# A change to a kernel

A Trainium2 kernel in raw Bass. Each change is traced through the code before it is run; then its result is given, and at the end why.

## The inputs

From the reference program:

~~~python
D_MODEL = 1024
BATCH = 1
SEQ = 256
DEPTH = 2
GRID_W = 64
CTX_LEN = 256
N_MIXERS = 3
N_MOD = 9
D_FF = 2816
MACARON_W = 0.5
NORM_EPS = 1e-6
NEG_INF = -1e9
DA_HEADS = 8
DA_HEAD_DIM = 64
DA_Q_BLOCK = 128
ROPE_BASE = 10000.0
ROPE_PAIRS = DA_HEAD_DIM // 4
NA_HEADS = 16
NA_HEAD_DIM = D_MODEL // NA_HEADS
NA_ROWS = 8
NA_COLS = 16
RW_HEAD = 64
RW_HEADS = D_MODEL // RW_HEAD
RW_DECAY_LORA = 64
RW_AAA_LORA = 64
RW_GATE_LORA = 160
RW_LN_EPS = 64e-5
HEAD_DIM = 64
N_EVEN = (DEPTH + 1) // 2
N_ODD = DEPTH // 2
D_FF_2 = ((8 * D_MODEL // 3 + 255) // 256) * 256
POOL_WINDOWS = (2, 4, 8, 16)
POOL_GROUPS = len(POOL_WINDOWS)
POOL_WIDTH = D_MODEL // 4
POOL_GC = POOL_WIDTH // POOL_GROUPS
ATTN_Q_HEADS = (3 * D_MODEL // 4) // HEAD_DIM
ATTN_KV_HEADS = ATTN_Q_HEADS // 3
GQA_GROUP = ATTN_Q_HEADS // ATTN_KV_HEADS
WINDOW = 128
ATTN_BLOCK = 128
ROPE_THETA = 10000.0
EVEN_IN = POOL_WIDTH + (ATTN_Q_HEADS + 2 * ATTN_KV_HEADS) * HEAD_DIM
CONV_CH = D_MODEL // 2
def setup_inputs(seed=0):
    out = dict(first_inputs(seed))
    for name, value in second_inputs(seed + 1).items():
        if name != "x":
            out[name + "_2"] = value
    return out
def setup_inputs(seed=0):
    import zlib
    import numpy as np
    out = dict(_drawn_inputs(seed))
    spreads = {}
    factors = {'na_rpb': 4.749,
     'ev_sink_2': 8.0,
     'cv_dw_b_2': 7.066,
     'cv_ln_g_2': 4.908,
     'cv_ln_b_2': 28.35,
     'ssm_conv_b_2': 3.985,
     'ssm_D_2': 6.189,
     'ssm_norm_w_2': 5.143}
    for name, (base, spread) in spreads.items():
        noise = np.random.default_rng([zlib.crc32(name.encode()), seed]).standard_normal(out[name].shape)
        drawn = base * np.exp(spread * noise) if base else spread * noise
        out[name] = jnp.asarray(drawn.astype(out[name].dtype))
    for name, factor in factors.items():
        out[name] = (out[name] * factor).astype(out[name].dtype)
    return out
~~~

## The kernel

This version passes the check below. Parts that the changes do not touch are left out, as marked.

~~~python
from contextlib import ExitStack
import numpy as np
import concourse.bass as bass
from concourse import mybir
F32 = mybir.dt.float32
F32R = mybir.dt.float32r
BF16 = mybir.dt.bfloat16
ACT = mybir.ActivationFunctionType
ALU = mybir.AluOpType
AX_X = mybir.AxisListType.X
P = 128
D = 1024
KT = D // P
SEQ = 256
BOTH = 2 * SEQ
# ... lines 16 to 19 left out
HD = 64
CHUNK = 2 * P
COLS = KT * CHUNK
# ... lines 23 to 26 left out
CONV_K = 31
SSM_H, SSM_G = 16, 4
# ... lines 29 to 35 left out
EV_HEADS = [0, 3, 1, 4, 2, 5, 6, 9, 7, 10, 8, 11]
# ... lines 37 to 107 left out
def build_program(nc, t, out):
    plan = weight_plan()
    slot_cols, first, count_of, source = [], {}, {}, []
    for name, src, row, n, cols in plan:
# ... lines 112 to 119 left out
    for n, (g, layer, m, kt, conds) in enumerate(ada):
# ... lines 121 to 123 left out
    with ExitStack() as ctx:
# ... lines 125 to 133 left out
        def sem(name):
            return ctx.enter_context(nc.semaphore(name))
# ... lines 136 to 150 left out
        A = place("pre_scale", [P, 6, 2, KT], F32)
        B = place("pre_shift", [P, 6, 2, KT], F32)
# ... lines 153 to 182 left out
        pairs = [ctx.enter_context(nc.psum_tensor(f"banks{2 * n}{2 * n + 1}", [P, 2, 512], F32)) for n in range(4)]
        bank = [pairs[n // 2][:, n % 2] for n in range(8)]
# ... lines 185 to 194 left out
        w_used = sem("w_used")
# ... lines 196 to 245 left out
        def w_high(g):
            return lead_hi[lead_of[g]] if g in lead_of else whi[:, ring_pos[g] % RING]
        def w_rest(g):
            return lead_lo[lead_of[g]] if g in lead_of else wlo[:, ring_pos[g] % RING]
# ... lines 250 to 287 left out
        def three(ps, hi_a, hi_b, lo_a, lo_b, first_, last_):
            nc.tensor.matmul(ps, hi_a, hi_b, start=first_, stop=False)
            nc.tensor.matmul(ps, hi_a, lo_b, start=False, stop=False)
            return nc.tensor.matmul(ps, lo_a, hi_b, start=False, stop=last_)
# ... lines 292 to 416 left out
        def post_square(s, c, tt, half, wait_taken=False):
# ... lines 418 to 529 left out
        def first_normed_act(tt):
# ... lines 531 to 533 left out
            for half in range(2):
                act.activation(normed(e)[:, HALF[half]], h[:, tt, HALF[half]], ACT.Identity,
                               scale=pre_col[:, 4, e:e + 1]).then_inc(xn_ready, 1)
# ... lines 537 to 550 left out
        def part_act(s, c, tt):
            act = nc.scalar
            e = pre_event(s, c, tt)
            cols = slice(tt * P, (tt + 1) * P)
# ... lines 555 to 568 left out
        def part_dve(s, c, tt):
            dve = nc.vector
            e = pre_event(s, c, tt)
            cols = slice(tt * P, (tt + 1) * P)
# ... lines 573 to 580 left out
        def first_part_act(half):
# ... lines 582 to 584 left out
            for k in range(4):
                kt = 4 * half + k
                ins = act.activation(first_cols(0)[:, kt], turned(0, 0, 0, half)[:, k], ACT.Identity,
                                     scale=A[:, 0, 0, kt:kt + 1], bias=B[:, 0, 0, kt:kt + 1])
# ... lines 589 to 602 left out
        def first_part_dve(half):
            dve = nc.vector
            for tt in range(2):
                kts, cols = slice(4 * half, 4 * half + 4), slice(tt * P, (tt + 1) * P)
                dve.wait_ge(uhi_ready, 2 * half + tt + 1)
                dve.tensor_tensor(u[:, 0, 1, kts, cols], first_cols(tt)[:, kts],
                                  u[:, 0, 0, kts, cols].bitcast(F32), ALU.subtract).then_inc(u_ready, 1)
# ... lines 610 to 629 left out
        def ffn_in_pe(s, c):
            pe = nc.tensor
            g0, b0 = first[f"in{s}{'xc'[c]}"], gates_before(s, c)
            def half_of(f, half, tt):
# ... lines 634 to 644 left out
                cols = slice(tt * P, (tt + 1) * P)
                ps, hi, lo = bank[in_bank(s, f, tt)], w_high(g), w_rest(g)
# ... lines 647 to 659 left out
                if tt == 1:
                    ins.then_inc(w_used, 1)
# ... lines 662 to 681 left out
        def turn_gate(s, c, f):
# ... lines 683 to 688 left out
            ps = bank[4 + f % 2]
# ... lines 690 to 694 left out
        def silu_act(s, c, f, tt):
# ... lines 696 to 699 left out
            else:
                act.wait_ge(w_used, slot_in(s, c, f, 1) + 1)
# ... lines 702 to 725 left out
        def out_pe(s, c, acts_hi, acts_lo, ready=None, after=None):
# ... lines 727 to 729 left out
            def slot(j, tt):
# ... lines 731 to 740 left out
                if tt == 1:
                    ins.then_inc(w_used, 1)
# ... lines 743 to 755 left out
        def ffn_out_pe(s, c):
# ... lines 757 to 767 left out
            def after(j):
# ... lines 769 to 891 left out
        proj_taken = sem("proj_taken")
        const_landed = sem("const_landed")
        rot_ready = sem("rot_ready")
        rope_done = sem("rope_done")
# ... lines 896 to 906 left out
        def region():
            where = [mix_at]
            def put(name, shape, dt=F32):
                size = (int(np.prod(shape[1:])) * 4 + 31) // 32 * 32
                where[0] += size
                assert where[0] <= mix_end, (name, where[0], mix_end)
                return place(name, shape, dt, offset=where[0] - size)
# ... lines 914 to 922 left out
        class Projection:
            def __init__(self, s, seg, kinds):
                self.s, self.g0, self.kinds = s, first[seg], kinds
                self.base = total["taken"]
# ... lines 927 to 932 stand in the diff
                kind, who = self.kinds[c][0], self.kinds[c][1]
                await_rest(pe, g)
                for m in tiles:
                    e = 2 * c + m
                    if kind == "f":
                        for stream in (0, 1) if who == "b" else (0,):
                            await_u(pe, self.s, stream, 0)
# ... lines 940 to 966 stand in the diff
            for j in range(count_of[f"out{s}{'xc'[c]}"]):
                highs(split_upto(s, c, j))
                if c:
# ... lines 970 to 1026 left out
        def ctx_pe(s, c):
            if c == 1:
                turn_pe(s, 1, 0)
            if c == 2:
# ... lines 1031 to 1037 stand in the diff
                total["item"] += len(items)
                total["copy"] += self.copies * len(items)
                if sinks:
                    total["sum"] += 2 * len(items)
# ... lines 1042 to 1047 stand in the diff
                if self.copies == 2:
                    return bank[5 + j][:, kt * P:(kt + 1) * P]
                return bank[5 + i % 2][:, j * SEQ + kt * P:j * SEQ + (kt + 1) * P]
            def out_bank(self, i):
                return bank[4 + i % 2 * 3][:, 0:P]
            def pe(self):
                pe = nc.tensor
                n = len(self.items)
                for i in range(n + 3):
                    if i < n:
                        it = self.items[i]
                        if "ready" in it:
                            pe.wait_ge(*it["ready"])
# ... lines 1061 to 1067 stand in the diff
                        t_ = i - 2
                        pe.wait_ge(att_p, self.n0 + t_ + 1)
                        if t_ >= 1 and self.copies == 2:
                            pe.wait_ge(att_pt, self.c0 + 2 * t_)
                        if t_ >= 2 and self.copies == 1:
                            pe.wait_ge(att_pt, self.c0 + t_ - 1)
                        for j in range(2):
                            for kt in range(self.keys // P):
                                ins = pe.transpose(self.turned(t_, j, kt),
                                                   self.exps(t_)[:, j, kt * P:(kt + 1) * P], ident[:])
                        ins.then_inc(att_turned, 1)
                    if i >= 3:
                        t_, it = i - 3, self.items[i - 3]
# ... lines 1081 to 1091 left out
            def act(self):
# ... lines 1093 to 1095 left out
                for i in range(n + 3):
                    if 2 <= i < n + 2:
# ... lines 1098 to 1101 left out
                        if self.copies == 2:
                            for j in range(2):
                                act.activation(attn_pt[:, t_ % 2, j], bank[5 + j].rearrange("p (k q) -> p k q", q=P),
                                               ACT.Copy).then_inc(att_pt, 1)
                        else:
                            act.activation(attn_pt[:, t_ % 2, :, 0:nk],
                                           bank[5 + t_ % 2].rearrange("p (j k q) -> p j k q", j=2, q=P), ACT.Copy)\
                                .then_inc(att_pt, 1)
                    if i < n:
                        if i >= 2:
# ... lines 1112 to 1118 stand in the diff
                            for j in range(2):
                                head = self.items[i]["head"] + j
                                act.activation(sink_e[:, 2 * i + j:2 * i + j + 1], pcol("sink", head, head + 1), ACT.Exp,
                                               bias=self.col(self.LEAST, i, j)).then_inc(att_sum, 1)
                    if i >= 3:
                        t_, it = i - 3, self.items[i - 3]
                        act.wait_ge(att_pv, self.n0 + t_ + 1)
                        act.activation(it["out"][0], self.out_bank(t_), ACT.Copy).then_inc(att_high, 1)
            def dve(self):
                dve = nc.vector
                n = len(self.items)
                for i in range(n + 4):
# ... lines 1131 to 1137 stand in the diff
                        for j in range(2):
                            least = minus_sink[:, it["head"] + j:it["head"] + j + 1] if self.sinks else \
                                self.col(self.LEAST_CTX, i, j, at=32)
                            part = scores[:, j, 0:SEQ]
                            dve.tensor_tensor_reduce(part, part, it["bias"][j], 1.0, least, ALU.add, ALU.min,
# ... lines 1143 to 1155 left out
                    if i >= 4:
                        t_, it = i - 4, self.items[i - 4]
# ... lines 1158 to 1169 left out
        def rope_pe(r0, t_, m, src, rot, taken):
            pe = nc.tensor
            pe.wait_ge(proj_taken, taken)
# ... lines 1173 to 1184 left out
        class DiffAttention:
            def __init__(self, s=1):
                put = region()
                self.s = s
                self.qk = put("da_qk", [P, 16, BOTH])
                self.v = put("da_v", [P, 4, D])
                self.o = put("da_o_tokens", [P, 4 * KT, P])
                self.rope = place("da_rope", [P, P + 2 * SEQ], F32, offset=mix_at + 77824)
                self.ohi = place("da_o_high", [P, KT, BOTH], F32R, offset=mix_at)
                self.olo = place("da_o_rest", [P, KT, BOTH], F32R, offset=mix_at + KT * BOTH * 4)
                self.proj = Projection(s, "v1x", ["tx"] * 4 + ["fb"] * 8 + ["tc"] * 4)
                self.r0 = total["rope"]
                total["rope"] += 16
                total["const"] += 1
                self.const = total["const"]
                items = []
                for hh in range(KT):
                    for qt in range(4):
                        k0 = 0 if qt < 2 else SEQ
                        keys = BOTH - k0
                        items.append({
                            "maps": [(self.qk[j * HD:(j + 1) * HD, hh, qt * P:(qt + 1) * P],
                                      self.qk[j * HD:(j + 1) * HD, 8 + hh, k0:BOTH]) for j in range(2)],
                            "keys": keys,
                            "v": [self.v[:, kt, hh * P:(hh + 1) * P] for kt in range(k0 // P, 4)]})
                self.items = items
                names = ["scored", "max", "exp", "probs", "turned", "copied", "pv", "taken", "mean", "root", "inverse",
                         "scaled", "o_turned", "high", "rest"]
                self.sem = {n: sem("da_" + n) for n in names}
            def loads(self, sp):
                sp.dma_start(self.rope[:], t["rope1"]).then_inc(const_landed, 16)
            def pe(self, pe):
# ... lines 1217 to 1225 left out
                pe.wait_ge(proj_taken, self.proj.base + self.proj.n)
                self.attend_pe()
            def out(self, pe):
# ... lines 1229 to 1234 left out
                def after(j):
# ... lines 1236 to 1239 left out
                out_pe(1, 0, tokens(self.ohi, 0), tokens(self.olo, 0),
                       ready=lambda k, tt: pe.wait_ge(self.sem["rest"], k + 1), after=turn_last)
                out_pe(1, 1, tokens(self.ohi, 1), tokens(self.olo, 1), after=after)
            def act(self, act):
                g0 = self.proj.g0
                for c in range(16):
                    ctx_act_squares(1, c)
                    highs(g0 + c + LEAD)
# ... lines 1248 to 1260 stand in the diff
                self.attend_act()
                self.root(1)
                for hh in range(4, KT):
                    self.high(hh)
            def dve(self, dve):
                g0 = self.proj.g0
# ... lines 1267 to 1303 left out
            def attend_pe(self):
                pe, S = nc.tensor, self.sem
                n = len(self.items)
                for i in range(n + 3):
                    if i < n:
                        it = self.items[i]
# ... lines 1310 to 1335 left out
            def attend_act(self):
                act, S = nc.scalar, self.sem
                n = len(self.items)
                for i in range(n + 3):
                    if 2 <= i < n + 2:
# ... lines 1341 to 1345 left out
                        act.activation(attn_pt1[:, t_ % 2, 0:nk],
                                       bank[6][:, 0:nk * P].rearrange("p (k q) -> p k q", q=P),
                                       ACT.Copy).then_inc(S["copied"], 1)
                    if i < n:
                        keys = self.items[i]["keys"]
# ... lines 1351 to 1372 left out
            def attend_dve(self):
                dve, S = nc.vector, self.sem
                n = len(self.items)
                for i in range(n + 2):
# ... lines 1377 to 1381 left out
                    if 1 <= i <= n:
                        t_ = i - 1
                        keys = self.items[t_]["keys"]
# ... lines 1385 to 1417 left out
            def scale(self, hh):
# ... lines 1419 to 1443 left out
        class Neighbourhood:
            def __init__(self, s=4):
                put = region()
                self.s = s
                self.q = put("na_q", [P, KT, SEQ])
                self.k = put("na_k", [P, KT, BOTH])
                self.v = put("na_v", [P, 4, D])
                self.bias = put("na_bias", [P, 2 * NA_H, SEQ])
                self.mask = put("na_mask", [P, SEQ])
                self.ohi, self.olo = u[:, 0, 0], u[:, 0, 1]
                self.proj = Projection(s, "v4x", ["tx"] * 4 + ["fx"] * 4 + ["fb"] * 4 + ["tc"] * 4)
                total["const"] += 2
                self.const = total["const"]
                self.masked = sem("na_bias_masked")
                items = []
                for pair in range(KT):
                    for qt in range(2):
                        cols = slice(qt * P, (qt + 1) * P)
                        both = (2 * pair, 2 * pair + 1)
                        items.append({
                            "q": [self.q[heads_in(hh), pair, cols] for hh in both],
                            "k": [self.k[heads_in(hh), pair, :] for hh in both],
                            "bias": [self.bias[:, 2 * hh + qt] for hh in both],
                            "v": [lambda kt, hh=hh: self.v[:, kt, hh * HD:(hh + 1) * HD] for hh in both],
                            "out": (self.ohi[:, pair, cols], self.olo[:, pair, cols])})
                self.att = Attention(items, BOTH)
# ... lines 1470 to 1477 left out
            def pe(self, pe):
# ... lines 1479 to 1481 left out
                pe.wait_ge(proj_taken, self.proj.base + self.proj.n)
                self.att.pe()
            def out(self, pe):
                out_pe(4, 0, lambda k, tt: self.ohi[:, k, tt * P:(tt + 1) * P],
                       lambda k, tt: self.olo[:, k, tt * P:(tt + 1) * P],
                       ready=lambda k, tt: pe.wait_ge(att_rest, self.att.n0 + 2 * k + 2))
            def act(self, act):
                g0 = self.proj.g0
                for c in range(16):
                    ctx_act_squares(4, c)
                    highs(g0 + c + LEAD)
# ... lines 1493 to 1507 stand in the diff
                for c in range(16):
                    ctx_dve_first(4, c)
                    rests(self.proj.g0 + c + LEAD)
                    ctx_dve(4, c)
                dve.wait_ge(self.masked, 2 * NA_H)
                self.att.dve()
        class Even:
# ... lines 1515 to 1522 stand in the diff
                self.pw = put("ev_pool_w", [P, 2 * HD])
                self.pooled = put("ev_pooled", [P, 2, SEQ])
                self.ohi = put("ev_o_high", [P, KT, SEQ], F32R)
                self.olo = put("ev_o_rest", [P, KT, SEQ], F32R)
                self.proj = Projection(s, "in7", ["tx"] * 2 + ["fx"] * 4)
                self.r0 = total["rope"]
                total["rope"] += 8
                total["const"] += 3
                self.const = total["const"]
                self.mixed, self.taken, self.done = sem("pool_mixed"), sem("pool_taken"), sem("pool_done")
                items = []
                for n in range(0, EV_QH, 2):
                    kvs = [EV_HEADS[n + j] // 3 for j in range(2)]
                    assert [kv % 2 for kv in kvs] == [0, 1]
                    for qt in range(2):
                        cols = slice(qt * P, (qt + 1) * P)
                        items.append({
                            "q": [self.q[heads_in(j), 2 + n // 2, cols] for j in range(2)],
                            "k": [self.q[heads_in(j), kvs[j] // 2, :] for j in range(2)],
                            "bias": [self.const_tile[:, qt * SEQ:(qt + 1) * SEQ]] * 2, "head": n,
# ... lines 1543 to 1549 stand in the diff
                    rope_pe(self.r0, t_, t_, self.q, self.rope[:, 0:P], self.proj.base + 4 + t_ + 1)
                if i == 0:
                    nc.tensor.wait_ge(proj_taken, self.proj.base + self.proj.n)
                if i == 2:
                    nc.tensor.wait_ge(rope_done, self.r0 + 8)
            def last_turns_dve(self, i):
# ... lines 1556 to 1564 left out
            def pe(self, pe):
                self.proj.pe_chunk(0, (0,))
                self.proj.pe_chunk(1, (0,))
                turn_pe(7, 0, 1)
                self.proj.pe_chunk(0, (1,))
                self.proj.pe_chunk(1, (1,))
                for c in range(1, 6):
                    if c > 1:
# ... lines 1573 to 1579 stand in the diff
                                m_w = self.const_tile[:, (2 + 2 * g + kt) * SEQ:(3 + 2 * g + kt) * SEQ]
                                ins = pe.matmul(bank[6 + g // 2][r, 0:SEQ], self.u[:, kt, g * HD:(g + 1) * HD], m_w,
                                                start=kt == 0, stop=kt == 1)
                            if g % 2:
# ... lines 1584 to 1594 left out
                pe.wait_ge(proj_taken, self.proj.base + self.proj.n - 2)
                pe.wait_ge(self.done, 4)
                self.att.pe()
            def out(self, pe):
                out_pe(7, 0, lambda k, tt: self.ohi[:, k, tt * P:(tt + 1) * P],
                       lambda k, tt: self.olo[:, k, tt * P:(tt + 1) * P],
                       ready=lambda k, tt: pe.wait_ge(att_rest, self.att.n0 + 2 * max(k - 1, 1)))
            def act(self, act):
                g0 = self.proj.g0
                load_table(ACT.Exp)
                for c in range(6):
# ... lines 1606 to 1618 stand in the diff
                            act.activation(self.pooled[:, n], bank[6 + n][:, 0:SEQ], ACT.Copy).then_inc(self.taken, 1)
                    if c == 3:
                        act.wait_ge(self.mixed, 3)
                        for n in range(2):
                            act.activation(self.ohi[:, n], bank[4 + n][:, 0:SEQ], ACT.Copy,
                                           scale=pcol("pool_scale", n, n + 1)).then_inc(self.taken, 1)
                self.att.act()
            def dve(self, dve):
                g0 = self.proj.g0
# ... lines 1628 to 1656 left out
        def attention_setup_act(act):
            act.wait_ge(lam_step, 1)
            act.activation(small[:, 6:8], small[:, 1:3], ACT.Exp).then_inc(lam_step, 1)
        lam_step = sem("lam_step")
        class Odd:
# ... lines 1662 to 1664 left out
            PRODUCTS = [*range(1, 18), *range(18, 40, 3), *range(43, 49)]
# ... lines 1666 to 1668 left out
            def __init__(self, s=10):
                put = region()
                self.s = s
                self.gp = put("od_glu_padded", [P, 4, SEQ + CONV_K - 1])
                self.g = put("od_glu", [P, 4, SEQ])
                self.xp_at = 4 * (4 * (SEQ + CONV_K - 1) + 4 * SEQ)
                self.xp = place("od_xbc_padded", [P, 16, SEQ + 3], F32, offset=mix_at + self.xp_at)
                put("od_xbc_padded_room", [P, 16, SEQ + 3])
                self.x = put("od_xbc", [P, 16, SEQ])
                self.x_at = self.xp_at + (16 * (SEQ + 3) * 4 + 31) // 32 * 32
                self.z = put("od_z", [P, KT, SEQ])
                self.sums = put("od_sums", [P, 2, 2, SEQ])
                self.tri = put("od_masks", [P, 2, SEQ])
                self.ohi = place("od_o_high", [P, 12, SEQ], F32R, offset=mix_at + self.xp_at)
                self.olo = place("od_o_rest", [P, 12, SEQ], F32R, offset=mix_at + self.x_at)
                self.sq = place("od_squares", [P, 2, BOTH], F32, offset=mix_at + 70400)
                self.dt = put("od_dt", [P, 6, 2 * 2 * SSM_H])
                self.ea = put("od_a", [P, 2 * SSM_H])
                self.cum = put("od_cum_parts", [P, 2 * SEQ], F32R)
                self.cols = put("od_cum_columns", [P, 2, 2, SSM_H])
                self.cut = put("od_cut", [P, 4, P], F32R)
                self.eye = put("od_eye", [P, P], F32R)
                self.pick = put("od_pick", [P, SSM_H], F32R)
                self.a3 = place("od_a_twice", [P, 2, 2, P], F32, offset=mix_at + 66720)
                self.xdt = [place("od_x_dt_forward", [P, 2, D], F32, offset=turned_at),
                            place("od_x_dt_backward", [P, 2, D], F32, offset=mix_at + self.xp_at + 4 * D)]
                self.cb = [place("od_cb_first", [P, 2, 2 * SEQ], F32, offset=u_at + 12 * SEQ * 4),
                           place("od_cb_last", [P, 2, 2 * SEQ], F32, offset=mix_at + self.xp_at + 12 * D)]
                self.yz = place("od_y", [P, KT, SEQ], F32, offset=turned_at + 2 * D * 4)
                self.prod = place("od_products", [P, 8, SEQ], F32, offset=turned_at + 2 * D * 4)
                self.seg = place("od_decays", [P, 2, 3 * SEQ], F32, offset=u_at)
                self.m = place("od_maps", [P, 2, 3 * SEQ], F32, offset=u_at + 6 * SEQ * 4)
                self.base = total["taken"]
                self.proj = Projection(s, "in10", ["fx"] * 4 + ["dx"] + ["fx"] * 12)
                self.proj.release = self.release
                total["const"] += 2
                self.const = total["const"]
                names = ["pads", "half_chunk", "sigmoid", "glu_tokens", "glu_turned", "glu", "product", "pool_tap", "glu_dve", "glu_pool", "conv_first", "dt_exp", "dt_u", "dt_log",
                         "a_exp", "a_room", "a_ready", "cum_ready", "cum_high", "cum_split", "cum_columns",
                         "tables", "picks", "conv", "x_done", "turned", "x_scaled", "cb", "cb_taken", "exponent", "decay", "maps_cut", "maps", "y_ps", "y_taken", "ln_sum", "ln_centred",
                         "ln_sq", "ln_var", "ln_root", "ln_scaled", "ln_act", "ln_hi", "ln_lo", "sq", "sq_used",
                         "root", "scaled", "hi", "lo"]
                self.sem = {n: sem("od_" + n) for n in names}
            def release(self, e):
                if e < 4:
                    return self.sem["glu_tokens"], e + 1
                return (self.sem["glu"], e // 2 + 1) if e < 8 else (proj_taken, self.base + e - 8 + 1)
            def first_pe(self, pe, c, tt, kts):
                g = self.proj.g0 + c
                tok = slice(tt * P, (tt + 1) * P)
# ... lines 1719 to 1722 left out
                for k in kts:
                    cols = slice(k * CHUNK, (k + 1) * CHUNK)
                    ins = three(bank[2 * c + tt][:, 0:CHUNK], u[:, 0, 0, k, tok], w_high(g)[:, cols], u[:, 0, 1, k, tok],
                                w_rest(g)[:, cols], k == 0, k == KT - 1)
                if kts[-1] == KT - 1:
                    ins.then_inc(w_used if tt else self.sem["half_chunk"], 1)
# ... lines 1729 to 1750 left out
            def pool_tap(self, pool, n, k):
                S = self.sem
                w, src = pcol("dw_w", n * CONV_K + k, n * CONV_K + k + 1), self.gp[:, n, k:k + SEQ]
                count = (n - 2) * CONV_K + k
# ... lines 1755 to 1761 left out
                else:
                    if count >= 2:
                        pool.wait_ge(S["glu_pool"], count - 1)
                    pool.tensor_scalar(tb[:, k % 2, 0:SEQ], src, w, None, ALU.mult).then_inc(S["pool_tap"], 1)
                    pool.wait_ge(S["pool_tap"], count - (n - 2) - sum(i < count for i in self.PRODUCTS))
                    term = tb[:, k % 2, 0:SEQ]
                pool.wait_ge(S["glu_pool"], count)
                pool.tensor_tensor(self.g[:, n], self.g[:, n], term, ALU.add).then_inc(S["glu_pool"], 1)
            def product(self, act, p):
                S, count = self.sem, self.PRODUCTS[p]
                n, k = 2 + count // CONV_K, count % CONV_K
                act.wait_ge(S["glu"], n + 1)
# ... lines 1774 to 1776 left out
                act.activation(self.prod[:, p % 8], src, ACT.Identity, scale=w).then_inc(S["product"], 1)
            def pool(self, pool):
                S = self.sem
                pool.wait_ge(w_used, self.proj.g0)
# ... lines 1781 to 1787 left out
                for n in (2, 3):
                    pool.wait_ge(S["glu"], n + 1)
# ... lines 1790 to 1804 left out
            def act(self, act):
                S, g0 = self.sem, self.proj.g0
# ... lines 1807 to 1810 left out
                for c in range(17):
                    highs(g0 + c + LEAD)
                    if c == 15:
                        act.wait_ge(S["cum_ready"], 1)
                        act.activation(self.cum[:], bank[7][:], ACT.Copy).then_inc(S["cum_high"], 1)
                    if 6 <= c < 14:
                        for idx in (2 * c - 12, 2 * c - 11):
                            act.wait_ge(proj_taken, self.base + 2 + idx + 1)
                            if idx >= 6:
                                act.wait_ge(S["conv"], 6 * (idx // 2 - 2))
                            act.activation(self.conv_sum(idx), self.xp[:, idx, 0:SEQ], ACT.Identity,
                                           scale=pcol("cw", idx * 4, idx * 4 + 1),
# ... lines 1823 to 1826 left out
                    if c < 2:
                        for tt in range(2):
                            if tt:
                                act.wait_ge(w_used, g0 + c + 1)
# ... lines 1831 to 1835 left out
                    act.wait_ge(w_used, g0 + c + 1)
# ... lines 1837 to 1841 left out
                    elif c == 4:
                        for m in range(2):
                            act.activation(self.dt[:, 0, 32 * m:32 * m + 32], bank[m][:, 0:2 * SSM_H], ACT.Copy)\
                                .then_inc(proj_taken, 1)
                    else:
                        for m in range(2):
# ... lines 1848 to 1854 left out
                            ins.then_inc(proj_taken, 1)
                    if c == 6:
                        act.wait_ge(S["dt_exp"], 1)
                        act.activation(self.dt[:, 1], self.dt[:, 1], ACT.Exp, scale=-1.0).then_inc(S["dt_exp"], 1)
                        act.activation(self.ea[:], pcol("a_log"), ACT.Exp).then_inc(S["a_exp"], 1)
# ... lines 1860 to 1863 left out
                    if c == 9:
                        act.wait_ge(const_landed, 16 * self.const)
                        act.activation(self.eye[:], ident[:], ACT.Copy).then_inc(S["tables"], 1)
                        act.activation(self.cut[:, 0:2].rearrange("p b n -> p (b n)"), self.tri[:, 0], ACT.Copy)\
                            .then_inc(S["tables"], 1)
                        act.activation(self.cut[:, 2], self.tri[:, 0, 0:P], ACT.Copy).then_inc(S["tables"], 1)
                        act.activation(self.cut[:, 3], self.tri[:, 1, P:SEQ], ACT.Copy).then_inc(S["tables"], 1)
                def cb_copy(g):
                    act.wait_ge(S["cb"], g + 1)
                    act.activation(self.cb[g // 2][:, g % 2], bank[2 + g % 2][:], ACT.Copy).then_inc(S["cb_taken"], 1)
# ... lines 1874 to 1880 left out
                for hh in range(SSM_H):
# ... lines 1882 to 1901 left out
                    if hh == 14:
                        for n in range(4):
# ... lines 1904 to 1907 left out
                            act.activation(self.ohi[:, n], self.g[:, n], ACT.Copy).then_inc(S["ln_hi"], 1)
# ... lines 1909 to 1913 left out
                for kt in range(KT):
                    act.wait_ge(S["scaled"], kt + 1)
                    act.activation(self.ohi[:, 4 + kt], self.yz[:, kt], ACT.Copy).then_inc(S["hi"], 1)
            def dve(self, dve):
                S, g0 = self.sem, self.proj.g0
                for c in range(17):
# ... lines 1920 to 1925 left out
                    if 1 <= c < 3:
                        dve.wait_ge(S["pads"], 4)
                        dve.wait_ge(S["glu_turned"], c)
                        dve.tensor_copy(self.gp[:, c - 1, CONV_K // 2:CONV_K // 2 + SEQ], bank[8 - c][:, 0:SEQ])\
                            .then_inc(S["glu"], 1)
                    if 2 <= c < 4:
                        dve.wait_ge(S["sigmoid"], c + 3)
                        dve.tensor_tensor(self.gp[:, c, CONV_K // 2:CONV_K // 2 + SEQ], bank[2 * c % 4][:, 0:SEQ],
                                          ta[:, c % 2, 0:SEQ], ALU.mult).then_inc(S["glu"], 1)
                        if c == 2:
                            dve.wait_ge(S["glu"], 2)
# ... lines 1937 to 1939 left out
                    if c == 5:
                        dve.wait_ge(proj_taken, self.base + 2)
                        for m in range(2):
                            cols = slice(32 * m, 32 * m + 32)
# ... lines 1944 to 2023 left out
            def maps(self, dve, hh):
# ... lines 2025 to 2030 left out
                wide = lambda ap: ap.rearrange("p (b n) -> p b n", n=SEQ)
# ... lines 2032 to 2053 left out
            def pe(self, pe):
# ... lines 2055 to 2075 left out
                pe.wait_ge(proj_taken, self.base + self.proj.n - 8)
# ... lines 2077 to 2192 left out
        def between_slots(sp, g):
# ... lines 2194 to 2205 left out
            if g in mixer_after:
                s = mixer_after[g]
                if s > 1:
                    sp.wait_ge(w_used, first["v4x" if s == 4 else f"in{s}"] + 2 * (s > 4))
# ... lines 2210 to 2355 left out
                    mixers[s].out(pe)
                else:
                    ffn_in_pe(s, 0)
                    ffn_out_pe(s, 0)
# ... lines 2360 to 2365 stand in the diff
def row_chunks(w):
    return w.reshape(-1, 2, P, D).transpose(0, 2, 1, 3).reshape(-1, P, 2 * D)
def col(v):
    return np.ascontiguousarray(v.reshape(-1, P).T)
def rows(v):
    return np.broadcast_to(v.reshape(1, -1), (P, v.size))
# ... lines 2372 to 2429 left out
def kernel(**inputs):
# ... lines 2431 to 2434 left out
    cat = np.concatenate
    hd = np.arange(HD)
    q_cols = cat([h * HD + hd for h in EV_HEADS])
    ev_in, ev_out = v["ev_w_in_2"][0], v["ev_w_out_2"][0]
    od_in = v["od_w_in_2"][0]
    glu = cat([od_in[:, c * 512 + n * P:c * 512 + (n + 1) * P] for n in range(4) for c in range(2)], axis=1)
    layers = [(0, 0), (0, 1), (1, 0), (1, 1)]
    ada = v["ada_w"]
    arrays = {
        "tokens": cat([v["x"][0], v["ctx"][0]]).reshape(4, P, D),
        "cond": np.stack([v["c"][0], v["c_ctx"]]),
        "w_ada": ada.transpose(0, 2, 1).reshape(2 * N_MOD * KT, P, D),
        "gain2": v["norm_w_2"].reshape(12, D),
        "w_ffn_in": cat([ffn_in_chunks(v["ffn_w_in"][a, b][:, :DFF], v["ffn_w_in"][a, b][:, DFF:]) for a, b in layers]
# ... lines 2449 to 2458 stand in the diff
        "na_bias": toeplitz_bias(v["na_rpb"][0]),
        "pool_w": np.ascontiguousarray(v["ev_pool_w_2"][0].reshape(2, P, HD).transpose(1, 0, 2).reshape(P, 2 * HD)),
    }
# ... lines 2462 to 2495 left out
~~~

## The check

Each version is built for the chip and then run in the instruction-level simulator with its race detector on. The run must end, and the outputs must be finite and agree with the reference within bounds. A version can fail by a data race, a semaphore race, a deadlock, NaN or inf, wrong values, a read of memory that it has not written, or a refusal by the build. The simulator fills memory that was never written with NaN and refuses most reads of bytes that still belong to an earlier tile. The race detector takes semaphore waits and drains, with what follows from them, as order. Queue order serves between TensorE's matmuls and transposes, except in the row-tile case below; on another engine it does not order a compute instruction's write after an earlier compute instruction's read, whatever the distance. It also counts as data races, when nothing orders them, two engines on one PSUM bank and 32-partition quadrant, reads included; two matmuls from different row tiles of one tiling mode into one bank and quadrant; and two Pool instructions in which different Q7 cores both read or both write the same 16 partitions, the cores being counted from each operand's start partition. A wait on an engine's compute instruction covers its earlier compute instructions. Most reads of SBUF or PSUM bytes last written under another tensor's name are refused, padding included.

## Change 1, to the kernel above

~~~diff
--- before.py
+++ after.py
@@ -927,6 +927,22 @@
                 self.release = None
                 self.n = 2 * len(kinds)
                 total["taken"] += self.n
+                group, self.group, self.filled = -1, [], []
+                for c, kind in enumerate(kinds):
+                    second = kind[0] == "t" and c % 2 == 1
+                    group += not second
+                    self.group.append(group)
+                    self.filled.append(second)
+            def half(self, c):
+                return c % 2 if self.kinds[c][0] == "t" else None
+            def bank_of(self, c, m):
+                return bank[2 * (self.group[c] % 2) + m]
+            def free_at(self, c, m):
+                old = self.group[c] - 2
+                if old < 0:
+                    return None
+                last = max(n for n in range(len(self.group)) if self.group[n] == old)
+                return self.base + (2 * last + 2 * m if self.filled[last] else 2 * last + m + 1)
             def pe_chunk(self, c, tiles=(0, 1)):
                 pe = nc.tensor
                 g = self.g0 + c
@@ -940,27 +956,37 @@
                             await_u(pe, self.s, stream, 1)
                     else:
                         await_u(pe, self.s, 1 if who == "c" else 0, m)
-                    if e >= 4:
-                        s_, count = self.release(e - 4) if self.release else (proj_taken, self.base + e - 3)
-                        pe.wait_ge(s_, count)
-                    if e == 2:
+                    if self.release:
+                        if e >= 4:
+                            pe.wait_ge(*self.release(e - 4))
+                    elif self.free_at(c, m) is not None and not self.filled[c]:
+                        pe.wait_ge(proj_taken, self.free_at(c, m))
+                    if self.group[c] == 1 and m == 0 and not self.filled[c]:
                         pe.wait_ge(y_taken, 4 * PASSES.index((self.s - 1, 1 if self.s < 5 else 0)) + 4)
+                    if kind == "t":
+                        stream, tok, half = 1 if who == "c" else 0, slice(m * P, (m + 1) * P), self.half(c)
+                        for k in range(4):
+                            kt, cols = 4 * half + k, slice(k * 512, (k + 1) * 512)
+                            ins = three(self.bank_of(c, m), u[:, stream, 0, kt, tok], w_high(g)[:, cols],
+                                        u[:, stream, 1, kt, tok], w_rest(g)[:, cols], kt == 0, kt == KT - 1)
+                        if m == 1:
+                            ins.then_inc(w_used, 1)
+                        continue
                     for k in range(KT):
                         if kind == "f":
                             cols = slice(k * CHUNK + m * P, k * CHUNK + (m + 1) * P)
                             w_hi, w_lo = w_high(g)[:, cols], w_rest(g)[:, cols]
                             if who == "b":
-                                ps = bank[e % 4].rearrange("p (a n) -> p a n", a=2)
+                                ps = self.bank_of(c, m).rearrange("p (a n) -> p a n", a=2)
                                 ins = three(ps, w_hi, u[:, :, 0, k], w_lo, u[:, :, 1, k], k == 0, k == KT - 1)
                             else:
-                                ins = three(bank[e % 4][:, 0:SEQ], w_hi, u[:, 0, 0, k], w_lo, u[:, 0, 1, k], k == 0,
-                                            k == KT - 1)
+                                ins = three(self.bank_of(c, m)[:, 0:SEQ], w_hi, u[:, 0, 0, k], w_lo, u[:, 0, 1, k],
+                                            k == 0, k == KT - 1)
                         else:
-                            wide = CHUNK if kind == "t" else 2 * SSM_H
-                            stream = 1 if who == "c" else 0
+                            wide = 2 * SSM_H
                             tok, cols = slice(m * P, (m + 1) * P), slice(k * wide, (k + 1) * wide)
-                            ins = three(bank[e % 4][:, 0:wide], u[:, stream, 0, k, tok], w_high(g)[:, cols],
-                                        u[:, stream, 1, k, tok], w_rest(g)[:, cols], k == 0, k == KT - 1)
+                            ins = three(self.bank_of(c, m)[:, 0:wide], u[:, 0, 0, k, tok], w_high(g)[:, cols],
+                                        u[:, 0, 1, k, tok], w_rest(g)[:, cols], k == 0, k == KT - 1)
                     if m == 1:
                         ins.then_inc(w_used, 1)
         def out_act(s, c):
@@ -1031,7 +1057,8 @@
                 turn_pe(s, 1, 1)
         class Attention:
             LEAST, SUM, INVERSE, LEAST_CTX = 0, 1, 2, 2
-            def __init__(self, items, keys, sinks=None, after=None):
+            def __init__(self, items, keys, sinks=None, after=None, turn=0):
+                self.turn = turn
                 self.items, self.keys, self.sinks, self.after = items, keys, sinks, after
                 self.n0, self.s0, self.c0 = total["item"], total["sum"], total["copy"]
                 self.copies = keys // SEQ
@@ -1042,6 +1069,8 @@
             def col(self, row, i, j=None, at=0):
                 m = at + 2 * i + (j or 0)
                 return attn_cols[:, row, m:m + (2 if j is None else 1)]
+            def scores(self, i):
+                return pairs[(i + self.turn) % 2]
             def exps(self, i):
                 return attn_e[:, 2 * (i % 2):2 * (i % 2) + 2, 0:self.keys]
             def turned(self, i, j, kt):
@@ -1061,7 +1090,7 @@
                         if i >= 2:
                             pe.wait_ge(att_exp, 2 * (self.n0 + i - 1))
                         for j in range(2):
-                            ins = pe.matmul(pairs[i % 2][:, j, 0:self.keys], it["q"][j], it["k"][j], start=True,
+                            ins = pe.matmul(self.scores(i)[:, j, 0:self.keys], it["q"][j], it["k"][j], start=True,
                                             stop=True)
                         ins.then_inc(att_scored, 1)
                     if 2 <= i < n + 2:
@@ -1112,7 +1141,7 @@
                             act.wait_ge(att_turned, self.n0 + i - 1)
                         for j in range(2):
                             act.wait_ge(att_least, 2 * (self.n0 + i) + j + 1)
-                            act.activation(self.exps(i)[:, j], pairs[i % 2][:, j, 0:self.keys], ACT.Exp, scale=-1.0,
+                            act.activation(self.exps(i)[:, j], self.scores(i)[:, j, 0:self.keys], ACT.Exp, scale=-1.0,
                                            bias=self.col(self.LEAST, i, j), accum_out=self.col(self.SUM, i, j))\
                                 .then_inc(att_exp, 1)
                         if self.sinks:
@@ -1131,7 +1160,7 @@
                     if i < n:
                         it = self.items[i]
                         dve.wait_ge(att_scored, self.n0 + i + 1)
-                        scores = pairs[i % 2]
+                        scores = self.scores(i)
                         if not self.sinks:
                             link(dve, dve.tensor_reduce(self.col(self.LEAST_CTX, i, at=32), scores[:, :, SEQ:self.keys],
                                                         AX_X, ALU.min))
@@ -1248,13 +1277,13 @@
                     ctx_act_roots(1, c)
                     act.wait_ge(w_used, g0 + c + 1)
                     for m in range(2):
-                        e = 2 * c + m
+                        e, ps = 2 * c + m, self.proj.bank_of(c, m)
                         if 4 <= c < 12:
-                            ins = act.activation(self.qk[:, e - 8], bank[e % 4], ACT.Copy, scale=0.125 if e < 16 else 1.0)
-                        else:
-                            v = self.v[:, m if c < 4 else 2 + m, c % 4 * CHUNK:(c % 4 + 1) * CHUNK]
-                            ins = act.activation(v, bank[e % 4][:, 0:CHUNK], ACT.Copy)
-                        ins.then_inc(proj_taken, 1)
+                            ins = act.activation(self.qk[:, e - 8], ps, ACT.Copy, scale=0.125 if e < 16 else 1.0)
+                            ins.then_inc(proj_taken, 1)
+                        elif c % 2:
+                            v = self.v[:, m if c < 4 else 2 + m, c % 4 // 2 * 512:(c % 4 // 2 + 1) * 512]
+                            act.activation(v, ps, ACT.Copy).then_inc(proj_taken, 2)
                     ctx_act(1, c)
                     if c == 3:
                         attention_setup_act(act)
@@ -1493,15 +1522,16 @@
                     ctx_act_roots(4, c)
                     act.wait_ge(w_used, g0 + c + 1)
                     for m in range(2):
-                        e = 2 * c + m
+                        e, ps = 2 * c + m, self.proj.bank_of(c, m)
                         if c < 4 or c >= 12:
-                            v = self.v[:, m if c < 4 else 2 + m, c % 4 * CHUNK:(c % 4 + 1) * CHUNK]
-                            ins = act.activation(v, bank[e % 4][:, 0:CHUNK], ACT.Copy)
+                            if c % 2:
+                                v = self.v[:, m if c < 4 else 2 + m, c % 4 // 2 * 512:(c % 4 // 2 + 1) * 512]
+                                act.activation(v, ps, ACT.Copy).then_inc(proj_taken, 2)
                         elif c < 8:
-                            ins = act.activation(self.q[:, e - 8], bank[e % 4][:, 0:SEQ], ACT.Copy, scale=-0.125)
+                            act.activation(self.q[:, e - 8], ps[:, 0:SEQ], ACT.Copy, scale=-0.125)\
+                                .then_inc(proj_taken, 1)
                         else:
-                            ins = act.activation(self.k[:, e - 16], bank[e % 4], ACT.Copy)
-                        ins.then_inc(proj_taken, 1)
+                            act.activation(self.k[:, e - 16], ps, ACT.Copy).then_inc(proj_taken, 1)
                     ctx_act(4, c)
                 self.att.act()
             def dve(self, dve):
@@ -1515,8 +1545,8 @@
             def __init__(self, s=7):
                 put = region()
                 self.s = s
-                self.u = put("ev_u", [P, 2, CHUNK])
-                self.v = put("ev_v", [P, 2, CHUNK])
+                self.uv = put("ev_uv", [P, 2, 2 * CHUNK])
+                self.u, self.v = self.uv[:, :, 0:CHUNK], self.uv[:, :, CHUNK:]
                 self.q = put("ev_qk", [P, 8, SEQ])
                 self.const_tile = put("ev_const", [P, 2 * SEQ + 8 * SEQ])
                 self.rope = put("ev_rope", [P, P + 2 * SEQ])
@@ -1543,7 +1573,8 @@
                             "v": [lambda kt, kv=kv: self.v[:, kt, kv * HD:(kv + 1) * HD] for kv in kvs],
                             "ready": (rope_done, self.r0 + 3 + n // 2),
                             "out": (self.ohi[:, 2 + n // 2, cols], self.olo[:, 2 + n // 2, cols])})
-                self.att = Attention(items, SEQ, sinks=True, after={"pe": self.last_turns_pe, "dve": self.last_turns_dve})
+                self.att = Attention(items, SEQ, sinks=True, after={"pe": self.last_turns_pe, "dve": self.last_turns_dve},
+                                     turn=1)
             def last_turns_pe(self, i):
                 if i < 2:
                     t_ = 6 + i
@@ -1573,7 +1604,7 @@
                         self.proj.pe_chunk(c)
                     if c == 2:
                         pe.wait_ge(const_landed, 16 * self.const)
-                        pe.wait_ge(proj_taken, self.proj.base + 2)
+                        pe.wait_ge(proj_taken, self.proj.base + 4)
                         for g in range(4):
                             r = heads_in(g)
                             for kt in range(2):
@@ -1606,13 +1637,13 @@
                     highs(g0 + c + LEAD)
                     act.wait_ge(w_used, g0 + c + 1)
                     for m in range(2):
-                        e = 2 * c + m
-                        if c < 2:
-                            ins = act.activation((self.u, self.v)[c][:, m], bank[e % 4][:, 0:CHUNK], ACT.Copy)
-                        else:
-                            ins = act.activation(self.q[:, e - 4], bank[e % 4][:, 0:SEQ], ACT.Copy,
+                        e, ps = 2 * c + m, self.proj.bank_of(c, m)
+                        if c == 1:
+                            act.activation(self.uv[:, m], ps, ACT.Copy).then_inc(proj_taken, 2)
+                        elif c >= 2:
+                            ins = act.activation(self.q[:, e - 4], ps[:, 0:SEQ], ACT.Copy,
                                                  scale=1.0 if e < 6 else -0.125)
-                        ins.then_inc(proj_taken, 1)
+                            ins.then_inc(proj_taken, 1)
                     if c == 2:
                         for n in range(2):
                             act.wait_ge(self.mixed, n + 1)
@@ -2360,6 +2391,8 @@
 def chunks_of(w, n=CHUNK):
     k, cols = w.shape
     return w.reshape(k // P, P, cols // n, n).transpose(2, 1, 0, 3).reshape(cols // n, P, k // P * n)
+def halves_of(w):
+    return w.reshape(2, 4, P, -1, 512).transpose(3, 0, 2, 1, 4).reshape(-1, P, COLS)
 def ffn_in_chunks(a, b):
     both = np.stack([a.reshape(2, 4, P, NF, CHUNK), b.reshape(2, 4, P, NF, CHUNK)], axis=4)
     return both.transpose(3, 0, 2, 1, 4, 5).reshape(2 * NF, P, COLS)
@@ -2449,10 +2482,13 @@
                         + [ffn_in_chunks(v["ffn_w_gate_2"][a, b], v["ffn_w_up_2"][a, b]) for a, b in layers]),
         "w_ffn_out": cat([row_chunks(v["ffn_w_out"][a, b]) for a, b in layers]
                          + [row_chunks(v["ffn_w_down_2"][a, b]) for a, b in layers]),
-        "w_mix": cat([chunks_of(w) for w in (
-            v["da_w_in"][0], v["na_w_in"][0],
-            ev_in[:, :256], ev_in[:, 1280:1536], ev_in[:, 1024:1280], ev_in[:, 256:1024][:, q_cols],
-            glu, od_in[:, 3072:4096], od_in[:, 2048:3072], od_in[:, 1024:2048])]),
+        "w_mix": cat([
+            chunks_of(v["da_w_in"][0][:, :2 * D]), halves_of(v["da_w_in"][0][:, 2 * D:]),
+            chunks_of(v["na_w_in"][0][:, :2 * D]), halves_of(v["na_w_in"][0][:, 2 * D:]),
+            halves_of(cat([ev_in[:, :256], ev_in[:, 1280:1536]], axis=1)),
+            chunks_of(ev_in[:, 1024:1280]), chunks_of(ev_in[:, 256:1024][:, q_cols]),
+            chunks_of(glu), chunks_of(od_in[:, 3072:4096]), chunks_of(od_in[:, 2048:3072]),
+            chunks_of(od_in[:, 1024:2048])]),
         "w_dt": chunks_of(od_in[:, 4096:4128], 2 * SSM_H),
         "w_mix_out": cat([row_chunks(w) for w in (v["da_w_out"][0], v["na_w_out"][0],
                                                   cat([ev_out[:256], ev_out[256:][q_cols]]), v["od_w_out_2"][0])]),
~~~

### Trace

1. Hunks in order.
 - `Projection.__init__` adds `group` and `filled`; new methods `half`, `bank_of`, `free_at`.
 - `pe_chunk`: new bank choice, new `proj_taken` wait, `y_taken` wait moved from `e == 2` to the first tile of group 1, and a "t" branch with 512-column blocks and half of K per chunk.
 - `Attention`: `turn` and `scores(i)` replace `pairs[i % 2]` in pe, act and dve.
 - `DiffAttention.act`, `Neighbourhood.act`: "t" chunks are copied only on odd c, 512 wide, with `then_inc(proj_taken, 2)`.
 - `Even`: `ev_uv` replaces `ev_u` and `ev_v`; `turn=1`; the pool wait becomes `base + 4`; its act loop copies at c == 1.
 - Host: `halves_of`, and `w_mix` rebuilt.

2. Groups by hand. For DiffAttention and Neighbourhood, `group += not second` gives c=0,1→0; c=2,3→1; c=4→2; up to c=11→9; c=12,13→10; c=14,15→11. Even: c=0,1→0, then c=2..5→1..4. Odd has no "t", so group equals c and `bank[2 * (c % 2) + m]` is the old `bank[e % 4]`. "t" runs always begin on an even c, so `c % 2` is the correct half.

3. Does the accumulation survive two chunks? Chunk 0, m=0 runs kt 0..3 into bank 0, with start only at `kt == 0`. Chunk 1, m=0 runs kt 4..7 in the same bank, stop at kt 7. Tile m=1 sits in bank 1. The Trainium skill's PSUM page says `first_mm` clears the bits of one bank over the quadrants written, so an open group in bank 0 is not hurt by the start in bank 1. Output is 512 fp32 columns, 2 KiB, exactly one bank.
 Even's order is chunk 0 m0, chunk 1 m0, `turn_pe(7, 0, 1)`, chunk 0 m1, chunk 1 m1. Bank 0 completes before bank 1 starts. The banks of `turn_pe` are left out, but in the old order too banks 0 and 2 held results across that same call. `w_used` is raised only at m == 1, once per chunk, in chunk order, so the ring count is unchanged.

4. Is `free_at` right when a drain adds 2? A filled pair ending at `last` begins at count 2*last-2; m=0 raises it to 2*last, m=1 to 2*last+2. The formula gives `2 * last + 2 * m`. For unfilled, `2 * last + m + 1`.
 DiffAttention: c=4 (banks 0,1) waits base+2 and base+4, the drains of c=1. c=5 waits base+6, +8, the drains of c=3. c=6 waits base+9, +10, from c=4. c=12 waits base+21, +22, from c=10. c=14 waits base+23, +24, from c=11. Chunks 13 and 15 need none, since they continue the same open group and the first half already waited.
 Even: c=2 has old=-1, None; c=3 waits base+2, +4; c=4 waits base+5, +6; c=5 waits base+7, +8. All agree with the ACT counts, and of PE's work each awaited drain needs only what is issued earlier, so no cycle.

5. The `y_taken` wait now comes at c=2, m=0 for streams with "t" pairs. Is anything unguarded earlier? Chunks 0 and 1 touch only banks 0 and 1, which were entered with no `y_taken` wait before as well; banks 2 and 3 are first touched by group 1, after the wait. Could another PE instruction have leaned on the old earlier position? `turn_pe` from `ctx_pe` at c=1 and Even's `turn_pe(7, 0, 1)` are candidates. `turn_pe`'s own waits and banks are left out, as is the order of `ctx_pe` against `pe_chunk`. The printed lines show no dependence; this stays a small residual doubt. A later wait cannot add a deadlock, as in the earlier kernel its count was reached with PE still at the earlier place.

6. ACT reads. At c odd, `act.wait_ge(w_used, g0 + c + 1)` covers the m=1 matmul of chunk c and, PE matmuls completing in order, all earlier ones, so both banks are complete. v columns: c=1→0:512, c=3→512:1024, c=13→0:512 with rows 2+m, c=15→512:1024. Shapes [P, 512] on both sides. No partial copy at even c, and nothing increments there; totals per pair stay 4, so `self.n = 2 * len(kinds)` still matches `base + n`.

7. Is `then_inc(proj_taken, 2)` legal? The printed code otherwise uses 1 on compute instructions. One Trainium skill line says compute semaphores increment by 1, in contrast with 16 for DMAs; whether that forbids 2 on an activation it does not say outright. `then_inc` takes a count, and a refusal is not shown by any line. Only ACT raises this semaphore, in order, so a jump from 2 to 4 meets no wait with a different meaning. This is a build risk, kept open but modest.

8. Even's readers. The pool matmuls read `self.u`, now complete only after c=1's drains, total base+4; the wait is `base + 4`, and ACT reaches it needing only w_used of chunks 0 and 1, both issued earlier. Rope waits `base + 4 + t_ + 1`: t_=0 gives base+5, the first tile of c=2, correct. `ev_uv` takes 2*512*4 = 4096 bytes against 2048+2048, so later offsets stand. Slicing `self.uv[:, :, 0:CHUNK]` again mirrors `u[:, 0, 0]` re-indexed as Neighbourhood's `ohi`. All bytes are written under `ev_uv` before any read.

9. Attention `turn=1`. Even's c=4 ends in banks 2,3 and c=5 in banks 0,1, swapped from before. Item 0 now scores into `pairs[1]`, freed by c=4 at base+10, which is `base + n - 2`. Item 1 uses `pairs[0]`, needing c=5's drains, base+12; `last_turns_pe(0)` waits `base + n`. The exact call point of `after` is left out, but item 1's need is the one the earlier parity had. Item 2 returns to pairs[1] after `att_exp` 2*(n0+1). All three engines use `scores(i)`. At the end, transposes of item 11 wait `att_p`, which follows its exps, so `out_pe` finds both pairs read. Neighbourhood keeps turn 0, after waiting base+n.

10. Host. `reshape(2, 4, P, -1, 512).transpose(3, 0, 2, 1, 4)` gives [block, half, p, k, col], rows of 4*512 = 2048 = COLS; the kernel's kt = 4*half+k with `k * 512` agrees. DA and NA: 8+4 rows, V still at rows 8..11. Even: 2+1+3 = 6, u and v in one block as cols 0:256 and 256:512. Row totals are unchanged, so `weight_plan` offsets hold.

11. Odd: `release(e - 4)` returns a pair and is unpacked for e ≥ 4; the "d" branch uses stream 0, which "dx" is. Unchanged in effect.

12. Weighing. No certain fault emerged. Residual risks are the moved `y_taken` wait beside unseen `turn_pe` banks, and the increment by 2. The riskiest new access is c=3's or c=4's reuse of banks 0,1 after a double-width drain, closed by `2 * last + 2 * m`. The forecast is a pass.

Verdict before the run: it passes the check (chance of passing: 84 in 100).

### Result

The version passed the check. It also gave the right result on a Trainium2 chip.

## Why change 1 passed

A near version failed with a data race:

~~~text
PsumBankConflict: PSUM bank conflict (core 0): Activation READ(banks01) and the earlier PE WRITE(banks01) both use PSUM bank 0, partitions 0-31, and nothing orders them: the earlier instruction is PE instruction #9187 and engine Activation is only synchronized with PE instructions through #9184.
Prior Instruction I-21693 :  PE Matmult wait:S[rope_done]>=19 out=[dt.float32@banks01_set:[[1024, 128], [1, 256]]] in=[dt.float32@ev_qk_108_set:[[2048, 64], [1, 256]], dt.float32@ev_qk_108_set+512:[[2048, 64], [1, 128]]] start_tensor_calc=True stop_tensor_calc=True tile_size=(64, 128) tile_position=(0, 0) 
[cut]
~~~

From that version to this one:

~~~diff
--- before.py
+++ after.py
@@ -1058,5 +1058,6 @@
         class Attention:
             LEAST, SUM, INVERSE, LEAST_CTX = 0, 1, 2, 2
-            def __init__(self, items, keys, sinks=None, after=None):
+            def __init__(self, items, keys, sinks=None, after=None, turn=0):
+                self.turn = turn
                 self.items, self.keys, self.sinks, self.after = items, keys, sinks, after
                 self.n0, self.s0, self.c0 = total["item"], total["sum"], total["copy"]
@@ -1069,4 +1070,6 @@
                 m = at + 2 * i + (j or 0)
                 return attn_cols[:, row, m:m + (2 if j is None else 1)]
+            def scores(self, i):
+                return pairs[(i + self.turn) % 2]
             def exps(self, i):
                 return attn_e[:, 2 * (i % 2):2 * (i % 2) + 2, 0:self.keys]
@@ -1088,5 +1091,5 @@
                             pe.wait_ge(att_exp, 2 * (self.n0 + i - 1))
                         for j in range(2):
-                            ins = pe.matmul(pairs[i % 2][:, j, 0:self.keys], it["q"][j], it["k"][j], start=True,
+                            ins = pe.matmul(self.scores(i)[:, j, 0:self.keys], it["q"][j], it["k"][j], start=True,
                                             stop=True)
                         ins.then_inc(att_scored, 1)
@@ -1139,5 +1142,5 @@
                         for j in range(2):
                             act.wait_ge(att_least, 2 * (self.n0 + i) + j + 1)
-                            act.activation(self.exps(i)[:, j], pairs[i % 2][:, j, 0:self.keys], ACT.Exp, scale=-1.0,
+                            act.activation(self.exps(i)[:, j], self.scores(i)[:, j, 0:self.keys], ACT.Exp, scale=-1.0,
                                            bias=self.col(self.LEAST, i, j), accum_out=self.col(self.SUM, i, j))\
                                 .then_inc(att_exp, 1)
@@ -1158,5 +1161,5 @@
                         it = self.items[i]
                         dve.wait_ge(att_scored, self.n0 + i + 1)
-                        scores = pairs[i % 2]
+                        scores = self.scores(i)
                         if not self.sinks:
                             link(dve, dve.tensor_reduce(self.col(self.LEAST_CTX, i, at=32), scores[:, :, SEQ:self.keys],
@@ -1571,5 +1574,6 @@
                             "ready": (rope_done, self.r0 + 3 + n // 2),
                             "out": (self.ohi[:, 2 + n // 2, cols], self.olo[:, 2 + n // 2, cols])})
-                self.att = Attention(items, SEQ, sinks=True, after={"pe": self.last_turns_pe, "dve": self.last_turns_dve})
+                self.att = Attention(items, SEQ, sinks=True, after={"pe": self.last_turns_pe, "dve": self.last_turns_dve},
+                                     turn=1)
             def last_turns_pe(self, i):
                 if i < 2:
~~~

Even's `c = 5` is group 4, so `bank_of` puts it in banks 0 and 1; under the old `e % 4` it sat in banks 2 and 3. Before `self.att.pe()` PE's last wait on `proj_taken` is for `self.proj.base + self.proj.n - 2`, base+10, which covers `c = 4`'s drains but not those of `c = 5` (base+11, base+12). Item 0 must therefore score outside banks 0 and 1. `turn=1` with `pairs[(i + self.turn) % 2]` sends it to `pairs[1]`, which `c = 4` has released.

The near version kept `pairs[i % 2]`. Its message shows a PE write to `banks01`, 128 by 256, from `ev_qk`, waiting `rope_done` >= 19. DiffAttention took 16 rope counts, so r0 = 16 and r0 + 3 is item 0 or 1; likely item 0, j=0. The unordered `Activation READ(banks01)` on bank 0 is likely the `c = 5`, m=0 copy. Nothing orders that write with the copy, which could read scores instead of the projection.

The deciding rule is in the message and on the PSUM page: two engines on one bank and quadrant need an order. In the earlier kernel, `e % 4` parity left `c = 5` in `pairs[1]`, so item 0 in `pairs[0]` was safe. The near version on a chip: not run.

The trace in hindsight. The forecast was right. Step 9 decided it: `c = 4` ends in banks 2 and 3, `c = 5` in banks 0 and 1, item 0 in `pairs[1]` needs only base+10. One sentence of step 5 is false for Even: its `pe` issues `pe_chunk(1, (0,))`, where the old `e == 2` wait stood, before `pe_chunk(0, (1,))`, so bank 1 was entered behind the `y_taken` wait in the earlier kernel and is entered ahead of it now. The run met no race there. Step 12 ranked the `2 * last + 2 * m` wait as riskiest; the near run failed at the `turn` lines that step 9 closed. Item 1's protection rests on the left-out call of `after`, step 5 on the left-out `turn_pe`, step 9's claim about `out_pe` on that function's left-out lines, and step 10's offsets on the left-out `weight_plan`. The result settles the doubts about the moved `y_taken` wait and about `then_inc(proj_taken, 2)`: this version built, met no race and gave the right result on a chip.

To carry over. When a change renumbers which PSUM banks a producer's last chunks use, recompute which bank the next phase enters first and compare it with a partial wait such as `n - 2`, since that wait may cover only the other pair.
